# Two transformer layers, then a modulated recurrent and attention block with MLP

A Trainium2 kernel in Tile, and a series of changes to it. Each change is traced through the code, then its result is given.

The kernel keeps the activations feature-major in `self.h` and runs two layers of FFN, mixing, FFN and `ple`, then a second block with a recurrent branch, three-branch attention and an MLP. `load` brings each weight block through a `ws` tile by DMA and splits it into a high and a low F32R half, and `mm3` adds three TensorE products into a `ps` tile, one of eight PSUM banks. ScalarE and VectorE evacuate the banks, with some elementwise work on GpSimd. A `Norm` postpones its reciprocal root and broadcast by counting `tick` calls, and `use` queues work until its tile exists. All waits between engines and all slot releases come from Tile, which derives them from each tile's accesses in code order.

## The inputs

The reference program's inputs, by name, type and shape:

~~~text
x: float32 [1, 512, 1024]
p: float32 [2, 1, 512, 256]
positions: int32 [1, 512]
ffn1_norm: float32 [2, 1024]
ffn1_w_gu: float32 [2, 1024, 5632]
ffn1_w_down: float32 [2, 2816, 1024]
mix_norm: float32 [2, 1024]
w_in: float32 [2, 1024, 4288]
conv_w: float32 [2, 3, 512]
w_conv_out: float32 [2, 512, 1024]
q_norm: float32 [2, 384]
kv_norm: float32 [2, 256]
w_uq: float32 [2, 384, 1536]
w_ukv: float32 [2, 256, 2048]
w_mla_out: float32 [2, 1024, 1024]
w_o: float32 [2, 1024, 1024]
ffn2_norm: float32 [2, 1024]
ffn2_w_gu: float32 [2, 1024, 5632]
ffn2_w_down: float32 [2, 2816, 1024]
ple_norm: float32 [2, 1024]
w_ple_gate: float32 [2, 1024, 1024]
w_ple_proj: float32 [2, 256, 1024]
final_norm: float32 [1024]
c_2: float32 [1, 1024]
ada_w_2: float32 [1, 1024, 6144]
ada_b_2: float32 [1, 6144]
pre_norm_mix_2: float32 [1, 1024]
w_in_2: float32 [1, 1024, 2328]
conv_w_2: float32 [1, 4, 512]
conv_b_2: float32 [1, 512]
lru_wa_2: float32 [1, 8, 64, 64]
lru_ba_2: float32 [1, 512]
lru_wx_2: float32 [1, 8, 64, 64]
lru_bx_2: float32 [1, 512]
lru_lambda_2: float32 [1, 512]
cmp_pos_k_2: float32 [1, 32, 64]
cmp_w1_k_2: float32 [1, 2048, 256]
cmp_w2_k_2: float32 [1, 256, 64]
cmp_pos_v_2: float32 [1, 32, 64]
cmp_w1_v_2: float32 [1, 2048, 256]
cmp_w2_v_2: float32 [1, 256, 64]
norm_rnn_out_2: float32 [1, 512]
norm_att_out_2: float32 [1, 512]
w_out_2: float32 [1, 1024, 1024]
post_norm_mix_2: float32 [1, 1024]
pre_norm_mlp_2: float32 [1, 1024]
w_ff1_2: float32 [1, 1024, 4096]
w_ff2_2: float32 [1, 4096, 1024]
post_norm_mlp_2: float32 [1, 1024]
~~~

## The kernel

This version passes the check below. Parts that the changes do not touch are left out, as marked.

~~~python
from contextlib import ExitStack
import numpy as np
import concourse.bass as bass
import concourse.tile as tile
from concourse import mybir
F32 = mybir.dt.float32
F32R = mybir.dt.float32r
I32 = mybir.dt.int32
AF = mybir.ActivationFunctionType
ALU = mybir.AluOpType
AX = mybir.AxisListType
T = 512
NT = T // 128
D = 1024
KD = D // 128
EPS = 1e-6
NEG = -1e30
FF = 2816
FF_PARTS = ((0, 6), (6, 6), (12, 5), (17, 5))
HEADS = 8
SCALE = 192 ** -0.5
WCH = 1024
_VEC = [
# ... lines 24 to 36 left out
NVEC = _o
class Norm:
    def __init__(self, k, acc, n, at=(1, 2)):
        self.k, self.acc, self.n, self.tile, self.wait = k, acc, n, None, []
        k.after(at[0], self.first)
        k.after(at[1], self.second)
    def first(self):
        self.r = self.k.rstd(self.acc, self.n)
    def second(self):
        self.tile = self.k.bcast(self.r)
        for f in self.wait:
            f(self.tile)
    def use(self, f):
        if self.tile is None:
            self.wait.append(f)
        else:
            f(self.tile)
class Kern:
    def __init__(self, tc, nc, es, a):
        self.tc, self.nc, self.a, self.es = tc, nc, a, es
        self.sb = es.enter_context(tc.tile_pool(name="sb", bufs=1))
        self.pp = es.enter_context(tc.tile_pool(name="pp", bufs=8, space=bass.MemoryType.PSUM))
        self.n = 0
        self.todo = []
        one = lambda shape, dt, name: self.sb.tile(shape, dt, name=name)
# ... lines 62 to 71 left out
    def after(self, n, f):
        self.todo.append([n, f])
    def tick(self):
        for e in self.todo:
            e[0] -= 1
        now = [e for e in self.todo if e[0] <= 0]
        self.todo = [e for e in self.todo if e[0] > 0]
        for e in now:
            e[1]()
    def nm(self, s):
        self.n += 1
        return f"{s}{self.n}"
    def t(self, w=T):
        x = self.sb.tile([128, T], F32, name=self.nm("t"), tag="t", bufs=4)
        return x if w == T else x[:, :w]
    def ps(self):
        return self.pp.tile([128, T], F32, name=self.nm("ps"), tag="ps")
    def small(self, w=NT, tag="sm", bufs=24):
        return self.sb.tile([128, w], F32, name=self.nm(tag), tag=f"{tag}{w}", bufs=bufs)
    def pair(self):
        return tuple(self.sb.tile([128, T], F32R, name=self.nm("pt"), tag="pt" + s, bufs=4) for s in ("h", "l"))
    def v(self, name, j=0):
        o = VOFF[name] + j
        return self.vec[:, o : o + 1]
    def split(self, src, hi, lo, scale=None, eng=None):
        nc = self.nc
        if scale is None:
            nc.scalar.activation(hi, src, AF.Copy)
            (eng or nc.vector).tensor_tensor(lo, src, hi.bitcast(F32), op=ALU.subtract)
        else:
            nc.scalar.activation(hi, src, AF.Copy, scale=scale)
            nc.vector.scalar_tensor_tensor(lo, src, scale, hi.bitcast(F32), op0=ALU.mult, op1=ALU.subtract)
    def load(self, ap, pieces=1, eng=None):
        n = ap.shape[-1]
        nc = self.nc
        s = self.sb.tile([128, WCH], F32, name=self.nm("ws"), tag="ws", bufs=2)
        m = n // pieces
        for i in range(0, n, m):
            nc.sync.dma_start(s[:, i : i + m], ap[:, i : i + m])
        hi = self.sb.tile([128, WCH], F32R, name=self.nm("wh"), tag="wh", bufs=3)
        lo = self.sb.tile([128, WCH], F32R, name=self.nm("wl"), tag="wl", bufs=3)
        for i in range(0, n, m):
            self.split(s[:, i : i + m], hi[:, i : i + m], lo[:, i : i + m], eng=eng)
        return hi, lo
    def mm3(self, out, L, R, start, stop):
        mm = self.nc.tensor.matmul
        mm(out, L[0], R[0], start=start, stop=False)
        mm(out, L[0], R[1], start=False, stop=False)
        mm(out, L[1], R[0], start=False, stop=stop)
    def gemm(self, out, w, off, x, nk, k0=0, ks=None, first=True, last=True):
        ks = list(range(nk)) if ks is None else ks
        for i, k in enumerate(ks):
            s = slice(off + k * 128, off + k * 128 + 128)
            self.mm3(out, (w[0][:, s], w[1][:, s]), (x[0][:, k0 + k], x[1][:, k0 + k]),
                     first and i == 0, last and i == len(ks) - 1)
        self.tick()
    def sums(self, acc):
        nc = self.nc
        ps = self.ps()
        for b in range(NT):
            nc.tensor.matmul(ps[:, b : b + 1], acc[:, b * 128 : b * 128 + 128], self.ones[:, :1], start=True, stop=True)
        return ps[:, :NT]
    def rstd(self, acc, n):
        v = self.small()
        self.nc.vector.tensor_scalar(v, self.sums(acc), 1.0 / n, EPS, op0=ALU.mult, op1=ALU.add)
        return self.rsqrt(v)
# ... lines 138 to 148 left out
    def bcast(self, r):
        nc = self.nc
        d = self.t()
        for b in range(NT):
            nc.vector.tensor_scalar(d[:, b * 128 : b * 128 + 128], self.ident, r[:, b : b + 1], None, op0=ALU.mult)
        ps = self.ps()
        nc.tensor.matmul(ps, self.ones, d, start=True, stop=True)
        o = self.sb.tile([128, T], F32, name=self.nm("rb"), tag="rb", bufs=2)
        nc.scalar.activation(o, ps, AF.Copy)
        return o
    def turned(self, P, order):
        nc = self.nc
        res = {}
        for ks in order:
            ps, m, o = self.ps(), self.pair(), 0
            for k in ks:
                for b in range(k, NT):
                    off = 128 * (b * (b + 1) // 2) + k * 128
                    nc.tensor.transpose(ps[:, o + (b - k) * 128 : o + (b - k) * 128 + 128], P[:, off : off + 128],
                                        self.ident)
                n = T - k * 128
                res[k] = tuple(z[:, o : o + n] for z in m)
                o += n
            self.split(ps[:, :o], *(z[:, :o] for z in m))
        return [res[k] for k in range(NT)]
    def score_tiles(self):
        a, b, c = self.ps(), self.ps(), self.ps()
        return [b[:, 384:], c[:, :256], b[:, :384], a]
    def sq_add(self, acc, src, first):
        nc = self.nc
        if first:
            nc.scalar.activation(acc, src, AF.Square)
        else:
            s = self.t()
            nc.scalar.activation(s, src, AF.Square)
            nc.gpsimd.tensor_tensor(acc, acc, s, op=ALU.add)
    def acc(self):
        return self.sb.tile([128, T], F32, name=self.nm("acc"), tag="acc", bufs=2)
    def prep(self, gname, alt=False):
        acc = self.acc()
        if alt:
            x = tuple(self.b1.tile([128, KD, T], F32R, name=self.nm("x"), tag=tag) for tag in ("mg", "gm"))
        else:
            x = (self.xh, self.xl)
        def operand(j):
            self.split(self.h[:, j], x[0][:, j], x[1][:, j], self.v(gname, j))
        def square(j):
            self.sq_add(acc, self.h[:, j], j == 0)
        def f(j):
            operand(j)
            square(j)
# ... lines 200 to 231 left out
        def evac(i, s, ps, rb):
            tt = self.t()
            nc.vector.tensor_tensor(tt, ps, rb, op=ALU.mult)
            if s == 0:
                sg[i] = self.t()
                nc.scalar.activation(sg[i], tt, AF.Silu)
            else:
                nc.vector.tensor_tensor(tt, sg.pop(i), tt, op=ALU.mult)
                self.split(tt, self.hh[:, i], self.hl[:, i])
# ... lines 241 to 257 left out
    def stack(self, src, dst, scale):
        nc = self.nc
        nc.scalar.activation(dst[0:64], src, AF.Copy, scale=scale)
        nc.vector.scalar_tensor_tensor(dst[64:128], src, scale, dst[0:64].bitcast(F32), op0=ALU.mult, op1=ALU.subtract)
# ... lines 262 to 271 left out
    def mix(self, l, rb, nxt):
# ... lines 273 to 277 left out
        def latent(i, ps, r):
            nc.vector.tensor_tensor(qc[:, i], ps, r, op=ALU.mult)
            self.sq_add(accs[i >= 2], qc[:, i], i in (0, 2))
        def latent_norm(i0, ni, name, r):
            for i in range(ni):
                nc.vector.scalar_tensor_tensor(qc[:, i0 + i], qc[:, i0 + i], self.v(f"{name}{l}", i), r,
                                               op0=ALU.mult, op1=ALU.mult)
                self.split(qc[:, i0 + i], self.hh[:, i0 + i], self.hl[:, i0 + i])
        def key_rope(ps, r):
            kr = self.t()
            nc.vector.tensor_tensor(kr, ps, r, op=ALU.mult)
            self.split(self.rope(kr), self.hh[:, 5], self.hl[:, 5])
# ... lines 290 to 300 left out
        for j in range(4):
            tt = []
            for s in range(3):
# ... lines 304 to 317 left out
                elif s == 2:
                    nc.gpsimd.tensor_tensor(o, o, tt[1], op=ALU.mult)
                tt.append(o)
            by.append(self.pair())
            self.split(tt[2], *by[-1])
        mg = self.b1.tile([128, KD, T], F32, name=self.nm("mg"), tag="mg")
        gm = self.b1.tile([128, KD, T], F32, name=self.nm("gm"), tag="gm")
        wc = None
        for j in range(KD):
            for s, dst in enumerate((mg, gm)):
                w = self.load(win[l, 18 + 2 * j + s])
                ps = self.ps()
                self.gemm(ps, w, 0, x, KD)
                nc.vector.tensor_tensor(dst[:, j], ps, rb.tile, op=ALU.mult)
                nc.scalar.activation(dst[:, j], dst[:, j], AF.Sigmoid)
            if j % 2 == 0:
                wc = self.load(a["w_conv_out"][l, j // 2])
            ps = self.ps()
            for k in range(4):
                o = (j % 2) * 512 + k * 128
                self.mm3(ps, (wc[0][:, o : o + 128], wc[1][:, o : o + 128]), by[k], k == 0, k == 3)
            nc.vector.tensor_tensor(mg[:, j], ps, mg[:, j], op=ALU.mult)
        early = []
        def fill():
            for j in range(2):
                w, ps = self.load(a["w_mla_out"][l, j]), self.ps()
                self.gemm(ps, w, 0, x, KD, ks=range(6), last=False)
                early.append((w, ps))
        self.attention(l, fill)
        merged = []
        for j in range(KD):
            if early:
                w, ps = early.pop(0)
                self.gemm(ps, w, 0, x, KD, ks=(6, 7), first=False)
            else:
                w, ps = self.load(a["w_mla_out"][l, j]), self.ps()
                self.gemm(ps, w, 0, x, KD)
            nc.vector.tensor_tensor(gm[:, j], ps, gm[:, j], op=ALU.mult)
            nc.gpsimd.tensor_tensor(gm[:, j], mg[:, j], gm[:, j], op=ALU.add)
            if j < 6:
                m = (self.hh[:, j], self.hl[:, j])
            else:
                m = self.pair()
            self.split(gm[:, j], *m)
            merged.append(m)
        for j in range(KD):
            w = self.load(a["w_o"][l, j])
            ps = self.ps()
            for k in range(KD):
# ... lines 367 to 370 left out
    def ple(self, l, rb, nxt):
        nc, a = self.nc, self.a
        pt = []
        for k in range(2):
            s = self.t()
            nc.sync.dma_start(s, a["p"][l, :, k])
            m = self.pair()
            self.split(s, *m)
            pt.append(m)
        def evac(j, ps, pp, r):
            g = self.t()
            nc.vector.tensor_tensor(g, ps, r, op=ALU.mult)
            nc.scalar.activation(g, g, AF.Sigmoid)
            nc.vector.tensor_tensor(g, g, pp, op=ALU.mult)
            nc.vector.tensor_tensor(self.h[:, j], self.h[:, j], g, op=ALU.add)
            nxt(j)
        wp = None
        for j in range(KD):
            w = self.load(a["w_ple_gate"][l, j])
            ps = self.ps()
            self.gemm(ps, w, 0, (self.xh, self.xl), KD)
            if j % 4 == 0:
                wp = self.load(a["w_ple_proj"][l, j // 4])
            pp = self.ps()
            for k in range(2):
                o = (j % 4) * 256 + k * 128
                self.mm3(pp, (wp[0][:, o : o + 128], wp[1][:, o : o + 128]), pt[k], k == 0, k == 1)
            rb.use(lambda r, j=j, ps=ps, pp=pp: evac(j, ps, pp, r))
    def attention(self, l, fill):
        nc, a, sb = self.nc, self.a, self.sb
        NB = NT
        xq = lambda k: (self.hh[:, 2 + k], self.hl[:, 2 + k])
        xkv = lambda k: (self.hh[:, k], self.hl[:, k])
        two = lambda tag, bufs=1, w=T: tuple(
            self.b1.tile([128, w], F32R, name=self.nm(tag), tag=tag + s, bufs=bufs) for s in ("h", "l"))
        st = {}
        def weights(p):
            w = a["w_uq"][l, p]
            st["w", p] = self.load(w[:, 768:]), self.load(w[:, :768]), self.load(a["w_ukv"][l, p])
        def rope(p):
            w = st["w", p][0]
            ps = self.ps()
            for k in range(3):
                s = slice(k * 128, k * 128 + 128)
                self.mm3(ps, (w[0][:, s], w[1][:, s]), xq(k), k == 0, k == 2)
            st["t", p] = self.rope(ps)
            rope_stack(2 * p)
        def rope_stack(h):
            st["qr", h] = self.b1.tile([128, T], F32R, name=self.nm("qr"), tag=f"qr{h % 2}")
            self.stack(st["t", h // 2][(h % 2) * 64 : (h % 2) * 64 + 64], st["qr", h], SCALE)
        def qk(h):
            p, o = divmod(h, 2)
            _, wq, wk = st["w", p]
            ps = self.ps()
# ... lines 425 to 436 left out
        def vproj(p):
            wk = st["w", p][2]
            V = tuple(self.b1.tile([128, NB, 256], F32R, name=self.nm("V"), tag="V" + s) for s in ("h", "l"))
            for b2 in range(2):
                ps = self.ps()
                for b in (2 * b2, 2 * b2 + 1):
                    o = ps[:, (b % 2) * 256 : (b % 2) * 256 + 256]
                    for k in range(2):
                        s = slice(512 + k * 256, 768 + k * 256)
                        X = tuple(z[:, b * 128 : b * 128 + 128] for z in xkv(k))
# ... lines 447 to 450 left out
        def scores(h):
            q, kk = st[h]
            qr = st["qr", h]
            P = st["P", h] = self.pbuf[:, (h % 2) * 1280 : (h % 2) * 1280 + 1280]
            tiles = self.score_tiles()
            sums, parts, off = self.small(), {}, 0
            for b in range(NT):
                parts[b] = P[:, off : off + b * 128 + 128]
                off += b * 128 + 128
            for b in (3, 2, 0, 1):
                n = (b + 1) * 128
                c = slice(n - 128, n)
                ps, p = tiles[b], parts[b]
                self.mm3(ps, (q[0][:, c], q[1][:, c]), (kk[0][:, :n], kk[1][:, :n]), True, False)
                nc.tensor.matmul(ps, qr[:, c], self.hh[:, 5, :n], start=False, stop=False)
                nc.tensor.matmul(ps, qr[:, c], self.hl[:, 5, :n], start=False, stop=True)
                nc.vector.memset(ps[0:64, n - 64 : n], NEG)
                m = self.small(1)
                nc.vector.tensor_reduce(m, ps, axis=AX.X, op=ALU.max, negate=True)
                nc.scalar.activation(p, ps, AF.Exp, bias=m, accum_out=sums[:, b : b + 1])
            nc.vector.reciprocal(sums, sums)
            for b in range(NT):
                nc.vector.tensor_scalar(parts[b], parts[b], sums[:, b : b + 1], None, op0=ALU.mult)
        def turn(h):
            st["pt", h] = self.turned(st["P", h], ((0,), (1, 3), (2,)))
        def av(h):
            V = st["V"]
            o = self.ps()
            c = slice((h % 2) * 128, (h % 2) * 128 + 128)
            pt = st["pt", h]
            for k in (0, 1, 3, 2):
                self.mm3(o[:, k * 128 :], (V[0][:, k, c], V[1][:, k, c]), pt[k], k == 0, k == 2)
            self.split(o, self.xh[:, h], self.xl[:, h])
# ... lines 484 to 487 left out
        for h in range(HEADS):
            scores(h)
            if h % 2 and h + 1 < HEADS:
                rope_stack(h + 2)
            if h:
# ... lines 493 to 505 left out
    def block1(self, upto=99):
        with self.tc.tile_pool(name="b1", bufs=1) as self.b1:
            return self._block1(upto)
    def _block1(self, upto):
        nc = self.nc
        self.pbuf = self.b1.tile([128, 5 * T], F32, name="pbuf")
        self.cos = self.b1.tile([128, T], F32, name="cos")
        self.sin = self.b1.tile([128, T], F32, name="sin")
        f = self.prep("ffn1_norm0")
        x = self.a["x"]
        nc.sync.dma_start(self.h[:, 0], x[:, 0])
        w0 = self.load(self.a["ffn1_gu"][0, 0, 0], 4)
        nc.sync.dma_start(self.h[:, 1:3], x[:, 1:3])
        nc.sync.dma_start(self.h[:, 3:5], x[:, 3:5])
        nc.sync.dma_start(self.h[:, 5:], x[:, 5:])
        nc.gpsimd.dma_start(self.ident, self.a["ident"])
        for j in range(KD):
            f.operand(j)
# ... lines 524 to 526 left out
        for l in range(2):
            for step, gname in (("ffn1", f"mix_norm{l}"), ("mix", f"ffn2_norm{l}"), ("ffn2", f"ple_norm{l}"),
# ... lines 529 to 532 left out
                extra = ()
                if l == 1 and step == "ffn2":
                    extra = self.mod_steps()
                f = self.fin_prep() if gname == "final_norm" else self.prep(gname, alt=step == "ple")
# ... lines 537 to 541 left out
                    self.ffn(l, step, x, rb, f, extra, w0 if n == 0 else None)
                n += 1
                if n == upto:
                    break
            if n == upto:
                break
        return f
    def mod_steps(self):
        nc, a = self.nc, self.a
        sc = self.pbuf[:, :D]
        mod = self.mod = self.sb.tile([128, 48], F32, name="mod")
        self.gv = self.sb.tile([128, 4, KD], F32, name="gv")
        def begin():
            nc.sync.dma_start(sc, a["c"].to_broadcast([128, D]))
            nc.scalar.activation(sc, sc, AF.Silu)
        stage = {}
        def step(m):
            q, i = divmod(m, 4)
            if i == 0:
                w = stage[0] = self.b1.tile([128, 4, D], F32, name=self.nm("ad"), tag=("mg", "gm")[q % 2])
                nc.sync.dma_start(w, a["ada_w"][q])
            w = stage[0][:, i]
            nc.vector.scalar_tensor_tensor(w, w, 1.0, sc, op0=ALU.mult, op1=ALU.mult, accum_out=mod[:, m : m + 1])
        def end():
            vs = lambda n, c: self.vec[:, VOFF[n] : VOFF[n] + c]
            nc.vector.tensor_tensor(mod, mod, vs("ada_b", 48), op=ALU.add)
            for i, (o, n) in enumerate(((8, "pre_mix"), (16, "post_mix"), (32, "pre_mlp"), (40, "post_mlp"))):
                nc.vector.scalar_tensor_tensor(self.gv[:, i], mod[:, o : o + 8], 1.0, vs(n, 8),
                                               op0=ALU.add, op1=ALU.mult)
            self.lru_decay()
        return [begin] + [(lambda m=m: step(m)) for m in range(48)] + [end]
    def lru_decay(self):
        nc = self.nc
        ts, tt, stt = nc.vector.tensor_scalar, nc.vector.tensor_tensor, nc.vector.scalar_tensor_tensor
        lam = self.vec[:, VOFF["lru_lam"] : VOFF["lru_lam"] + 4]
        self.sp4 = self.sb.tile([128, 4], F32, name="sp4")
        self.sp8 = self.sb.tile([128, 4], F32, name="sp8")
        x, n, r, p, e, z, z2, b = (self.small(tag="lr", bufs=8) for _ in range(8))
        stt(x, lam, -1.0, lam, op0=ALU.mult, op1=ALU.min)
        ts(x, x, -87.0, None, op0=ALU.max)
        ts(n, x, float(1.0 / np.log(2.0)), 12582912.0, op0=ALU.mult, op1=ALU.add)
        ts(n, n, -12582912.0, None, op0=ALU.add)
        c1 = 0.693359375
        stt(r, n, -c1, x, op0=ALU.mult, op1=ALU.add)
        stt(r, n, float(c1 - np.log(2.0)), r, op0=ALU.mult, op1=ALU.add)
        fact = 5040.0
        ts(p, r, 1.0 / fact, None, op0=ALU.mult)
# ... lines 589 to 605 left out
    def fin_prep(self):
        acc, acc2 = self.acc(), self.acc()
        def f(j):
            self.sq_add(acc, self.h[:, j], j == 0)
            self.nc.vector.tensor_scalar(self.h[:, j], self.h[:, j], self.v("final_norm", j), None, op0=ALU.mult)
            self.sq_add(acc2, self.h[:, j], j == 0)
        f.acc, f.acc2 = acc, acc2
        return f
    def modulate(self, rb, gi, sh):
        nc = self.nc
        for j in range(KD):
            t = self.t()
            nc.vector.tensor_tensor(t, self.h[:, j], rb, op=ALU.mult)
            nc.vector.tensor_scalar(t, t, self.gv[:, gi, j : j + 1], self.mod[:, sh + j : sh + j + 1],
                                    op0=ALU.mult, op1=ALU.add)
            self.split(t, self.xh[:, j], self.xl[:, j])
    def gelu2(self, src, t):
        nc = self.nc
        nc.scalar.activation(t, src, AF.Square)
        nc.vector.tensor_scalar(t, t, 0.044715, 1.0, op0=ALU.mult, op1=ALU.add)
        nc.vector.tensor_tensor(t, t, src, op=ALU.mult)
        nc.scalar.activation(t, t, AF.Tanh, scale=float(np.sqrt(2.0 / np.pi)))
        nc.vector.scalar_tensor_tensor(t, t, 1.0, src, op0=ALU.add, op1=ALU.mult)
        return t
    def block2(self, f, out):
# ... lines 631 to 642 left out
        def x2():
            b1 = self.bcast(r1)
            for j in range(KD):
                nc.gpsimd.tensor_tensor(self.h[:, j], self.h[:, j], b1, op=ALU.mult)
        self.after(8, x2)
        with self.tc.tile_pool(name="b2", bufs=1) as self.b2:
# ... lines 649 to 653 left out
    def mixer(self):
# ... lines 655 to 657 left out
        dist = b2.tile([128, T], F32, name="dist")
        nc.sync.dma_start(dist, a["dist"])
        bc = b2.tile([128, 2, T], F32, name="bc")
        nc.sync.dma_start(bc, a["dist_c"])
        def zt(i):
            w = self.load(a["w_in2"][i], eng=nc.gpsimd if i % 2 else None)
            ps = self.ps()
            self.gemm(ps, w, 0, x, KD)
            return ps
        xc = b2.tile([128, 4, T], F32, name="xc")
        pbuf = b2.tile([128, 3 * 1280], F32, name="pbuf2")
# ... lines 669 to 679 left out
        V = b2.tile([128, NT, 4, 128], F32R, name="Vp")
        gates = b2.tile([128, NT, 24], F32, name="gates")
# ... lines 682 to 696 left out
        for br in range(2):
            ps = zt(6 + br)
            hidden(0, br)
            for g in range(2):
                i, gs = br * 2 + g, slice(g * 64, g * 64 + 64)
                self.split(ps[gs], self.hh[gs, i], self.hl[gs, i])
                for z in (self.hh, self.hl):
                    nc.sync.dma_start(z[64 - g * 64 : 128 - g * 64, i].bitcast(F32), z[gs, i].bitcast(F32))
        Q = b2.tile([128, 8, T], F32R, name="Qs", tag="Q")
        for i in range(4):
            ps = zt(8 + i)
            hidden(*((0, 2), (0, 3), (1, 0), (1, 1))[i])
            for g in range(2):
                self.stack(ps[g * 64 : g * 64 + 64], Q[:, g * 4 + i], 0.125)
        wv = [self.load(a["w_v2"][:, i * 840 : min(i * 840 + 840, 2240)]) for i in range(3)]
        for b in range(NT):
            ps = self.ps()
# ... lines 714 to 723 left out
        tiny = b2.tile([128, 1], F32, name="tiny")
# ... lines 725 to 733 left out
        for j in range(4):
            p, w = sg[:, j], self.t()
            nc.vector.scalar_tensor_tensor(w, p, 2.0, p, op0=ALU.subtract, op1=ALU.mult)
            nc.scalar.activation(w, w, AF.Sqrt, scale=-1.0, bias=tiny)
            nc.gpsimd.tensor_tensor(xc[:, j], xc[:, j], w, op=ALU.mult)
            nc.vector.tensor_scalar(p, p, -1.0, 1.0, op0=ALU.mult, op1=ALU.add)
            nc.vector.tensor_tensor_scan(xc[:, j], p, xc[:, j], 0.0, op0=ALU.mult, op1=ALU.add)
        P, st = {}, {"p": 0}
        def cmp_scores(g):
            ps = self.ps()
            for hh in range(4):
                for b in range(NT):
                    o = ps[:, (b * 4 + hh) * 32 : (b * 4 + hh) * 32 + 32]
                    q = Q[:, g * 4 + hh, b * 128 : b * 128 + 128]
                    mm(o, q, kc[0][:, g * 32 : g * 32 + 32], start=True, stop=False)
                    mm(o, q, kc[1][:, g * 32 : g * 32 + 32], start=False, stop=True)
            t = b2.tile([128, T], F32, name=self.nm("cs"), tag="cs", bufs=2)
            t3 = t.rearrange("p (i n) -> p i n", n=32)
            nc.vector.tensor_tensor(t, ps, bc[:, g], op=ALU.add)
            m, s = self.small(16, bufs=6), self.small(16, bufs=6)
            nc.vector.tensor_reduce(m, t3, axis=AX.X, op=ALU.max)
            bro = lambda v: v.unsqueeze(2).to_broadcast([128, 16, 32])
            nc.vector.tensor_tensor(t3, t3, bro(m), op=ALU.subtract)
            nc.scalar.activation(t, t, AF.Exp)
            nc.vector.tensor_reduce(s, t3, axis=AX.X, op=ALU.add)
            nc.vector.reciprocal(s, s)
            s3 = s.rearrange("p (b h) -> p b h", h=4)
            nc.vector.tensor_tensor(s3, s3, gates[:, :, g * 4 : g * 4 + 4], op=ALU.mult)
            nc.vector.tensor_tensor(t3, t3, bro(s), op=ALU.mult)
            st["c", g] = t
        def cmp_turn(g):
            t, pt = st["c", g], self.ps()
            for b in range(NT):
                c = slice(b * 128, b * 128 + 128)
                nc.tensor.transpose(pt[:, c], t[:, c], self.ident)
            self.split(pt, self.hh[:, 4 + g], self.hl[:, 4 + g])
        def alibi(h):
            st["bias", h] = b2.tile([128, T], F32, name=self.nm("bias"), tag="bias", bufs=2)
            nc.vector.tensor_scalar(st["bias", h], dist, float(2.0 ** -(h + 1)), None, op0=ALU.mult)
        def scores(h, br):
            g = h // 4
            bias = st["bias", h]
            P[h, br] = pbuf[:, st["p"] * 1280 : st["p"] * 1280 + 1280]
            st["p"] = (st["p"] + 1) % 3
            f, parts, off = self.small(), {}, 0
            for b in range(NT):
                parts[b] = P[h, br][:, off : off + b * 128 + 128]
                off += b * 128 + 128
            tiles = self.score_tiles()
            for b in (3, 2, 0, 1):
                n = b * 128 + 128
                q = Q[:, h, n - 128 : n]
                ps, p = tiles[b], parts[b]
                mm(ps, q, self.hh[:, br * 2 + g, :n], start=True, stop=False)
                mm(ps, q, self.hl[:, br * 2 + g, :n], start=False, stop=True)
                m = self.small(1)
                nc.vector.tensor_tensor_reduce(out=p, in0=ps, in1=bias[:, 512 - n :], scale=-1.0,
                                               scalar=3e38, op0=ALU.add, op1=ALU.min, accum_out=m)
                nc.scalar.activation(p, p, AF.Exp, bias=m, scale=-1.0, accum_out=f[:, b : b + 1])
            nc.vector.reciprocal(f, f)
            nc.vector.tensor_tensor(f, f, gates[:, :, (1 + br) * 8 + h], op=ALU.mult)
            for b in (3, 2, 1, 0):
                p = parts[b]
                if b > 1:
                    nc.gpsimd.tensor_tensor(p, p, f[:, b : b + 1].to_broadcast([128, b * 128 + 128]), op=ALU.mult)
                else:
                    nc.vector.tensor_scalar(p, p, f[:, b : b + 1], None, op0=ALU.mult)
        att = {}
        def turn_p(h, br):
            st["pt", h, br] = self.turned(P[h, br], ((0,), (1, 3), (2,)))
        def av(h, br):
            g, i = divmod(h, 4)
            if br == 0:
                st["o"] = self.ps()
            o = st["o"]
            pt = st["pt", h, br]
            for k in (0, 1, 3, 2):
                for z in range(2):
                    mm(o[:, k * 128 :], V[:, k, br * 2 + g], pt[k][z], start=br + k + z == 0, stop=False)
            if br == 0:
                return
            mm(o, vc[:, g, i], self.hh[:, 4 + g], start=False, stop=False)
            mm(o, vc[:, g, i], self.hl[:, 4 + g], start=False, stop=True)
            if i not in att:
                att[i] = self.t()
            t = self.t()
            nc.scalar.activation(t[:64], o[64:], AF.Copy)
            nc.vector.tensor_tensor(att[i][g * 64 : g * 64 + 64], o[:64], t[:64], op=ALU.add)
            if g == 1:
                self.split(att[i], self.xh[:, 4 + i], self.xl[:, 4 + i], self.v("norm_att", i))
                self.sq_add(acc_a, att[i], i == 0)
        def gate(j):
            ps = zt(12 + j)
            t = self.gelu2(ps, self.t())
            nc.vector.scalar_tensor_tensor(xc[:, j], t, 0.5, xc[:, j], op0=ALU.mult, op1=ALU.mult)
            self.sq_add(acc_r, xc[:, j], j == 0)
        def rnn_out(r):
            for j in range(4):
                nc.vector.scalar_tensor_tensor(xc[:, j], xc[:, j], self.v("norm_rnn", j), r, op0=ALU.mult, op1=ALU.mult)
                self.split(xc[:, j], self.xh[:, j], self.xl[:, j])
        units = [(h, br) for h in (0, 4, 1, 5, 2, 6, 3, 7) for br in range(2)]
        acc_r = self.acc()
        alibi(units[0][0])
        gate(0)
        hidden(1, 2)
        turn(0)
        gate(1)
        hidden(1, 3)
        second(0)
        scores(*units[0])
        gate(2)
        cmp_scores(0)
        turn(1)
        scores(*units[1])
        alibi(units[2][0])
        gate(3)
        cmp_scores(1)
        second(1)
        acc_a = self.acc()
        Norm(self, acc_r, 512, (2, 4)).use(rnn_out)
        y = self.y = [xc[:, j] for j in range(4)]
        half = self.out_half(a["w_out2"][0], 0, lambda j, ps: nc.scalar.activation(y[j], ps, AF.Copy))
        for n in range(2, 16):
            turn_p(*units[n - 2])
            scores(*units[n])
            if n < 4:
                cmp_turn(n - 2)
            if n % 2 and n < 15:
                alibi(units[n + 1][0])
            self.tick()
            av(*units[n - 2])
            if n in (7, 9, 11, 13):
                half(1)
        yq = b2.tile([128, 4, T], F32, name="yq", tag="Q")
        y.extend(yq[:, j] for j in range(4))
        half(1)
        turn_p(*units[14])
        half(1)
        av(*units[14])
        turn_p(*units[15])
        half(1)
        av(*units[15])
# ... lines 876 to 878 left out
        def fin(j, ps, r):
            t = self.t()
            nc.vector.tensor_tensor(t, ps, r, op=ALU.mult)
            nc.vector.tensor_tensor(y[j], y[j], t, op=ALU.add)
            self.sq_add(acc, y[j], j == 0)
        self.out_half(a["w_out2"][1], 4, lambda j, ps: na.use(lambda r: fin(j, ps, r)))(KD)
    def out_half(self, wa, k0, f):
        st = [0, None]
        def go(n):
            for _ in range(n):
                j = st[0]
                if j % 2 == 0:
                    st[1] = self.load(wa[j // 2])
                ps = self.ps()
                self.gemm(ps, st[1], (j % 2) * 512, (self.xh, self.xl), 4, k0=k0)
                f(j, ps)
                st[0] += 1
        return go
# ... lines 897 to 915 left out
    def compress(self, blk):
        nc, a, b2 = self.nc, self.a, self.b2
        kc = tuple(b2.tile([128, 64], F32R, name="kc" + s) for s in ("h", "l"))
        vc = b2.tile([128, 2, 4, 128], F32R, name="vc")
        nc.vector.memset(vc.bitcast(F32), 0.0)
        st = {}
        def hidden(kv, c):
            if c == 0:
                st["ps", kv] = self.ps()[:64, :256]
            ps = st["ps", kv]
            w = self.load(a["cmp_w1"][kv, c])
            for jj in range(4):
                j = c * 4 + jj
                m = blk[kv][j // 8]
                s = slice((j % 8) * 64, (j % 8) * 64 + 64)
                ws = slice(jj * 256, jj * 256 + 256)
                self.mm3(ps, (m[0][:, s], m[1][:, s]), (w[0][:, ws], w[1][:, ws]), j == 0, j == 15)
            if c < 3:
                return
            hid = b2.tile([64, 256], F32, name=self.nm("hid"), tag="hid", bufs=1)
# ... lines 936 to 949 left out
        def second(kv):
            m = st["m", kv]
            w2 = self.load(a["cmp_w2"][kv])
            if kv == 0:
                ps = self.ps()[:, :64]
                for k in range(2):
                    self.mm3(ps, tuple(z[:, k * 128 : k * 128 + 128] for z in w2),
                             tuple(z[:, k * 64 : k * 64 + 64] for z in m), k == 0, k == 1)
                self.split(ps, *kc)
                return
            for g in range(2):
                ps = self.ps()[:, :64]
                for k in range(2):
                    s = slice((k * 2 + g) * 128, (k * 2 + g) * 128 + 128)
                    self.mm3(ps, (m[0][:, s], m[1][:, s]), tuple(z[:, k * 128 : k * 128 + 64] for z in w2),
                             k == 0, k == 1)
                for i in range(4):
                    r = slice(i * 32, i * 32 + 32)
                    self.split(ps[r], vc[r, g, i, :64], vc[r, g, i, 64:])
# ... lines 969 to 984 left out
    def mlp(self):
        nc, a = self.nc, self.a
        y2 = self.b2.tile([128, KD, T], F32, name="y2", tag="Q")
# ... lines 988 to 991 left out
        for part, ni in enumerate(parts):
            for i in range(ni):
                w = self.load(a["w_ff1"][i0 + i])
                ps = self.ps()
                self.gemm(ps, w, 0, (self.xh, self.xl), KD)
                t = self.t()
                nc.scalar.activation(t, ps, AF.Relu)
                nc.vector.tensor_tensor(t, t, ps, op=ALU.mult)
                self.split(t, self.hh[:, i], self.hl[:, i])
            for j in range(KD):
                w = self.load(a["w_ff2"][j][:, i0 * 128 : (i0 + ni) * 128])
                ps = self.ps()
                self.gemm(ps, w, 0, (self.hh, self.hl), ni)
                if part == 0:
                    nc.scalar.activation(y[j], ps, AF.Copy)
# ... lines 1007 to 1011 left out
def layout(inp):
    g = {k: np.asarray(v) for k, v in inp.items()}
    o = {}
    def cols(w, idx=None):
        k, n = w.shape
        return w.reshape(k // 128, 128, n // 128, 128).transpose(2, 1, 0, 3).reshape(n // 128, 128, k)
    def group(c, m):
        n, p, k = c.shape
        return c.reshape(n // m, m, p, k).transpose(0, 2, 1, 3).reshape(n // m, p, m * k)
    feat = lambda v: v.reshape(-1, 128).T
    o["x"] = g["x"][0].T.reshape(KD, 128, T).transpose(1, 0, 2)
    o["p"] = g["p"][:, 0].transpose(0, 2, 1).reshape(2, 2, 128, T).transpose(0, 2, 1, 3)
    o["positions"] = g["positions"].reshape(1, T)
    for w in ("ffn1", "ffn2"):
        gu = g[f"{w}_w_gu"]
# ... lines 1027 to 1030 left out
    for m in g["w_in"]:
        b, c, v, q, kv, kr, gc, gm = (m[:, s[i] : s[i + 1]] for i in range(8))
        parts = [cols(kv), cols(q), cols(np.concatenate([kr, kr], 1)),
                 np.stack([cols(c), cols(v), cols(b)], 1).reshape(12, 128, D),
                 np.stack([cols(gc), cols(gm)], 1).reshape(16, 128, D)]
        win.append(np.concatenate(parts))
    o["w_in"] = np.stack(win)
    o["w_conv_out"] = np.stack([group(cols(m), 2) for m in g["w_conv_out"]])
    o["w_mla_out"] = np.stack([cols(m) for m in g["w_mla_out"]])
    o["w_o"] = np.stack([cols(m) for m in g["w_o"]])
    o["w_ple_gate"] = np.stack([cols(m) for m in g["w_ple_gate"]])
    o["w_ple_proj"] = np.stack([group(cols(m), 4) for m in g["w_ple_proj"]])
    uq, ukv = [], []
    for m, n in zip(g["w_uq"], g["w_ukv"]):
        q = m.reshape(384, HEADS, 192)
        kv = n.reshape(256, HEADS, 256)
        for p in range(4):
            hs = slice(2 * p, 2 * p + 2)
            nope = group(cols(q[:, hs, :128].reshape(384, 256)), 2)[0]
            rope = cols(q[:, hs, 128:].reshape(384, 128))[0]
            uq.append(np.concatenate([nope, rope], 1))
            kn = group(cols(kv[:, hs, :128].reshape(256, 256)), 2)[0]
            vv = kv[:, hs, 128:].reshape(2, 128, 256).transpose(1, 0, 2).reshape(128, 512)
            ukv.append(np.concatenate([kn, vv], 1))
    o["w_uq"] = np.stack(uq).reshape(2, 4, 128, 1152)
    o["w_ukv"] = np.stack(ukv).reshape(2, 4, 128, 1024)
    inv = (10000.0 ** (-np.arange(0, 64, 2) / 64)).astype(np.float32)
    vecs = {"inv_freq": np.tile(inv, 4)[:, None],
            "rope_sign": np.tile(np.repeat(np.float32([1, -1]), 32), 2)[:, None],
            "final_norm": feat(g["final_norm"])}
    for l in range(2):
        for n in ("ffn1_norm", "mix_norm", "ffn2_norm", "ple_norm", "q_norm", "kv_norm"):
            vecs[f"{n}{l}"] = feat(g[n][l])
        vecs[f"conv_w{l}"] = feat(g["conv_w"][l].reshape(-1))
    b = {n[:-2]: v for n, v in g.items() if n.endswith("_2")}
    perm = np.concatenate([np.arange(64) + 64 * (gr * 4 + i) for i in range(4) for gr in range(2)])
    o["c"] = b["c"]
    o["ada_w"] = b["ada_w"][0].T.reshape(12, 4, 128, D).transpose(0, 2, 1, 3)
    z = np.cumsum([0, 512, 512, 512] + [128] * 6 + [24])
    gr, xr, q, kc, vc, ks, vs, kw, vw, gt = (b["w_in"][0][:, z[i] : z[i + 1]] for i in range(10))
    o["w_in2"] = np.concatenate([cols(m) for m in (xr, kc, vc, ks, kw, q[:, perm], gr)])
    o["w_v2"] = np.concatenate([vs, vw, gt], 1).reshape(8, 128, 280).transpose(1, 0, 2).reshape(128, 2240)
    lw = np.zeros((128, 2, 4, 128), np.float32)
    for i, n in enumerate(("lru_wa", "lru_wx")):
        for k in range(8):
            r = slice((k % 2) * 64, (k % 2) * 64 + 64)
            lw[r, i, k // 2, r] = b[n][0, k]
    o["w_lru"] = lw.reshape(128, 1024)
    o["cmp_w1"] = np.stack([b[n][0].reshape(4, 4, 128, 256).transpose(0, 2, 1, 3).reshape(4, 128, 1024)
                            for n in ("cmp_w1_k", "cmp_w1_v")])
    wk, wv = (b[n][0].reshape(2, 128, 64).transpose(1, 0, 2) for n in ("cmp_w2_k", "cmp_w2_v"))
    o["cmp_w2"] = np.stack([np.concatenate([w, w], 2).reshape(128, 256) for w in (wk, wv)])
    wo = b["w_out"][0]
    o["w_out2"] = np.stack([group(cols(wo[:512]), 2), group(cols(wo[512:][perm]), 2)])
# ... lines 1085 to 1087 left out
    dd = qi + 384 - np.arange(T)[None]
    o["dist"] = np.where(dd >= 0, -dd, NEG).astype(np.float32)
    t = np.arange(NT)[None, :] * 128 + qi
    n = np.arange(32)
    dc = t[:, :, None] - (16 * n + 31)
    dc = np.where((dc >= 0) & (n < 31), -dc.astype(np.float64), NEG)
    sl = 2.0 ** -np.arange(1.0, 9.0).reshape(2, 4)
    o["dist_c"] = (dc[:, None, :, None] * sl[:, None, :, None]).astype(np.float32).reshape(128, 2, T)
    for n in ("ada_b", "conv_b", "lru_ba", "lru_bx"):
        vecs[n] = feat(b[n][0])
    vecs["lru_lam"] = feat(b["lru_lambda"][0])
    vecs["conv_w"] = feat(b["conv_w"][0].reshape(-1))
    vecs["pre_mix"], vecs["post_mix"] = feat(b["pre_norm_mix"][0]), feat(b["post_norm_mix"][0])
    vecs["pre_mlp"], vecs["post_mlp"] = feat(b["pre_norm_mlp"][0]), feat(b["post_norm_mlp"][0])
    vecs["norm_rnn"], vecs["norm_att"] = feat(b["norm_rnn_out"][0]), feat(b["norm_att_out"][0][perm])
    vecs["cmp_ok"] = (t >= 31).astype(np.float32)
    for n in ("k", "v"):
        vecs[f"pos_{n}"] = b[f"cmp_pos_{n}"][0].reshape(16, 2, 64).transpose(1, 2, 0).reshape(128, 16)
    o["vec"] = np.concatenate([vecs[n] for n, _ in _VEC], 1)
    o["ident"] = np.eye(128, dtype=np.float32)
    return {k: np.ascontiguousarray(v) for k, v in o.items()}
def kernel(**inputs):
    import concourse.bacc as bacc
    from concourse.bass_utils import run_bass_kernel_spmd
    nc = bacc.Bacc("TRN2", target_bir_lowering=False, num_devices=1)
    arrays, args = {}, {}
    for n, v in layout(inputs).items():
        arrays[f"in_{n}_dram"] = v
        args[n] = nc.dram_tensor(f"in_{n}_dram", v.shape, mybir.dt.from_np(v.dtype), kind="ExternalInput").ap()
    out = nc.dram_tensor("out_0_dram", (128, KD, T), F32, kind="ExternalOutput").ap()
# ... lines 1118 to 1121 left out
    y = r.results[0]["out_0_dram"]
    return np.ascontiguousarray(y.transpose(2, 1, 0).reshape(1, T, D))
~~~

## The check

Each version is built for the chip and then run in the instruction-level simulator with its race detector on. The run must end, and the outputs must be finite and agree with the reference within bounds. A version can fail by a data race (a PSUM bank conflict among them), a semaphore race, a deadlock, NaN or inf, wrong values, a read of memory that it has not written, or a refusal by the build. The simulator fills memory that was never written with NaN and refuses most reads of bytes that still belong to an earlier tile. Tile gives a tile its slot at its first write; tiles of one tag take their slots in the order in which the code first writes them, while other ready work may be reordered; a deadlock over slots is found when the kernel is built.

## Change 1, to the kernel above

~~~diff
--- before.py
+++ after.py
@@ -386,15 +386,15 @@
             nxt(j)
         wp = None
         for j in range(KD):
-            w = self.load(a["w_ple_gate"][l, j])
-            ps = self.ps()
-            self.gemm(ps, w, 0, (self.xh, self.xl), KD)
             if j % 4 == 0:
                 wp = self.load(a["w_ple_proj"][l, j // 4])
             pp = self.ps()
             for k in range(2):
                 o = (j % 4) * 256 + k * 128
                 self.mm3(pp, (wp[0][:, o : o + 128], wp[1][:, o : o + 128]), pt[k], k == 0, k == 1)
+            w = self.load(a["w_ple_gate"][l, j])
+            ps = self.ps()
+            self.gemm(ps, w, 0, (self.xh, self.xl), KD)
             rb.use(lambda r, j=j, ps=ps, pp=pp: evac(j, ps, pp, r))
     def attention(self, l, fill):
         nc, a, sb = self.nc, self.a, self.sb
@@ -554,13 +554,9 @@
         def begin():
             nc.sync.dma_start(sc, a["c"].to_broadcast([128, D]))
             nc.scalar.activation(sc, sc, AF.Silu)
-        stage = {}
         def step(m):
-            q, i = divmod(m, 4)
-            if i == 0:
-                w = stage[0] = self.b1.tile([128, 4, D], F32, name=self.nm("ad"), tag=("mg", "gm")[q % 2])
-                nc.sync.dma_start(w, a["ada_w"][q])
-            w = stage[0][:, i]
+            w = self.sb.tile([128, WCH], F32, name=self.nm("ws"), tag="ws", bufs=2)[:, :D]
+            nc.sync.dma_start(w, a["ada_w"][m])
             nc.vector.scalar_tensor_tensor(w, w, 1.0, sc, op0=ALU.mult, op1=ALU.mult, accum_out=mod[:, m : m + 1])
         def end():
             vs = lambda n, c: self.vec[:, VOFF[n] : VOFF[n] + c]
@@ -769,7 +765,7 @@
             self.split(pt, self.hh[:, 4 + g], self.hl[:, 4 + g])
         def alibi(h):
             st["bias", h] = b2.tile([128, T], F32, name=self.nm("bias"), tag="bias", bufs=2)
-            nc.vector.tensor_scalar(st["bias", h], dist, float(2.0 ** -(h + 1)), None, op0=ALU.mult)
+            nc.gpsimd.tensor_scalar(st["bias", h], dist, float(2.0 ** -(h + 1)), None, op0=ALU.mult)
         def scores(h, br):
             g = h // 4
             bias = st["bias", h]
@@ -794,26 +790,27 @@
             nc.vector.tensor_tensor(f, f, gates[:, :, (1 + br) * 8 + h], op=ALU.mult)
             for b in (3, 2, 1, 0):
                 p = parts[b]
-                if b > 1:
+                if br:
                     nc.gpsimd.tensor_tensor(p, p, f[:, b : b + 1].to_broadcast([128, b * 128 + 128]), op=ALU.mult)
                 else:
                     nc.vector.tensor_scalar(p, p, f[:, b : b + 1], None, op0=ALU.mult)
         att = {}
         def turn_p(h, br):
-            st["pt", h, br] = self.turned(P[h, br], ((0,), (1, 3), (2,)))
+            st["pt", h, br] = self.turned(P[h, br], ((2,), (1, 3), (0,)))
         def av(h, br):
             g, i = divmod(h, 4)
             if br == 0:
                 st["o"] = self.ps()
+                mm(st["o"], vc[:, g, i], self.hh[:, 4 + g], start=True, stop=False)
+                mm(st["o"], vc[:, g, i], self.hl[:, 4 + g], start=False, stop=False)
             o = st["o"]
             pt = st["pt", h, br]
-            for k in (0, 1, 3, 2):
+            for k in (2, 1, 3, 0):
                 for z in range(2):
-                    mm(o[:, k * 128 :], V[:, k, br * 2 + g], pt[k][z], start=br + k + z == 0, stop=False)
+                    mm(o[:, k * 128 :], V[:, k, br * 2 + g], pt[k][z], start=False,
+                       stop=br == 1 and k == 0 and z == 1)
             if br == 0:
                 return
-            mm(o, vc[:, g, i], self.hh[:, 4 + g], start=False, stop=False)
-            mm(o, vc[:, g, i], self.hl[:, 4 + g], start=False, stop=True)
             if i not in att:
                 att[i] = self.t()
             t = self.t()
@@ -849,6 +846,8 @@
         gate(3)
         cmp_scores(1)
         second(1)
+        cmp_turn(0)
+        cmp_turn(1)
         acc_a = self.acc()
         Norm(self, acc_r, 512, (2, 4)).use(rnn_out)
         y = self.y = [xc[:, j] for j in range(4)]
@@ -856,8 +855,6 @@
         for n in range(2, 16):
             turn_p(*units[n - 2])
             scores(*units[n])
-            if n < 4:
-                cmp_turn(n - 2)
             if n % 2 and n < 15:
                 alibi(units[n + 1][0])
             self.tick()
@@ -1065,7 +1062,7 @@
     b = {n[:-2]: v for n, v in g.items() if n.endswith("_2")}
     perm = np.concatenate([np.arange(64) + 64 * (gr * 4 + i) for i in range(4) for gr in range(2)])
     o["c"] = b["c"]
-    o["ada_w"] = b["ada_w"][0].T.reshape(12, 4, 128, D).transpose(0, 2, 1, 3)
+    o["ada_w"] = b["ada_w"][0].T.reshape(48, 128, D)
     z = np.cumsum([0, 512, 512, 512] + [128] * 6 + [24])
     gr, xr, q, kc, vc, ks, vs, kw, vw, gt = (b["w_in"][0][:, z[i] : z[i + 1]] for i in range(10))
     o["w_in2"] = np.concatenate([cols(m) for m in (xr, kc, vc, ks, kw, q[:, perm], gr)])
~~~

This reorders the loads in `ple`, passes `ada_w` block by block through `ws`, moves some scaling to GpSimd, calls `cmp_turn` before the loop, and reverses the group order in `turn_p` and, to match, in `av`. Two things are to be checked: whether `av`'s opening `vc` matmul starts every column of `o` that later matmuls add to, and whether each `ws` tile holds block `m` when `step(m)` reads it.

`o` is a `ps` tile of 512 fp32 columns, one full bank. `vc[:, g, i]` has 128 columns and `self.hh[:, 4 + g]` has T = 512, so the `start=True` matmul writes all of `o`. By the Trainium skill's page "PSUM — Partial Sum Buffer", matmuls without that flag add where the written bits are set, so the second `vc` matmul and eight `V` matmuls per `br` accumulate. Both `cmp_turn` calls follow `cmp_scores(1)` and `second(1)` and precede `av(*units[0])` at n = 2, so both operands are written.

`reshape(48, 128, D)` puts row 128m + p in block m, partition p, as `reshape(12, 4, 128, D)` did with m = 4q + i. D equals `WCH`, so the DMA fills the tile that `step(m)` then reads. A `ws` slot is released by its own tile's reader, which waits for no later `ws` tile.

The new GpSimd operands, `p`, `f`, `dist` and `bias`, lie in SBUF. In `ple`, `wp` holds one of three `wh` and `wl` slots while each `w` passes through the other two.

Verdict: it passes the check.

Result: the version passed the check.

## Change 2, to the kernel above

~~~diff
--- before.py
+++ after.py
@@ -800,7 +800,7 @@
                     nc.vector.tensor_scalar(p, p, f[:, b : b + 1], None, op0=ALU.mult)
         att = {}
         def turn_p(h, br):
-            st["pt", h, br] = self.turned(P[h, br], ((0,), (1, 3), (2,)))
+            st["pt", h, br] = self.turned(P[h, br], ((2,), (1, 3), (0,)))
         def av(h, br):
             g, i = divmod(h, 4)
             if br == 0:
~~~

This makes `turn_p` ask `turned` for key blocks 2, then 1 and 3, then 0, while `av` still reads 0, 1, 3, 2. Two things are to be checked: whether the four `pt` slots can be released and refilled without a circular wait under the two orders, and whether `res[k]` still gives `av` the columns of block `k`.

`pair` draws from `pth` and `ptl` with `bufs=4`. One `turned` call now writes three pairs in the order block 2, blocks 1 and 3, block 0. `av` for that unit reads block 0 first and block 2 last, so all three must be held together; three fit in four slots. The following `turn_p` puts its first pair in the fourth slot, and its second and third wait for the earlier `av`. That `av` needs its three finished pairs, `V`, at `br` = 1 also `vc` and the slices that an earlier `cmp_turn` filled, and `o`, which is first written in `ps` before the three `ps` tiles of the following `turned`. Nothing it needs stands behind the waiting splits, so the slots are released.

Inside `turned`, `o` restarts at 0 for each group. Group (2,) gives `res[2]` columns 0 to 255. Group (1, 3) gives `res[1]` columns 0 to 383 and `res[3]` columns 384 to 511. Group (0,) gives `res[0]` all 512. The return is `[res[k] for k in range(NT)]`, indexed by block, so `pt[k]` has width 512 - 128k, the width of `o[:, k * 128 :]`.

Verdict: it passes the check.

Result: the version passed the check.

## Change 3, to the kernel above

~~~diff
--- before.py
+++ after.py
@@ -769,7 +769,7 @@
             self.split(pt, self.hh[:, 4 + g], self.hl[:, 4 + g])
         def alibi(h):
             st["bias", h] = b2.tile([128, T], F32, name=self.nm("bias"), tag="bias", bufs=2)
-            nc.vector.tensor_scalar(st["bias", h], dist, float(2.0 ** -(h + 1)), None, op0=ALU.mult)
+            nc.gpsimd.tensor_scalar(st["bias", h], dist, float(2.0 ** -(h + 1)), None, op0=ALU.mult)
         def scores(h, br):
             g = h // 4
             bias = st["bias", h]
~~~

This moves the multiplication in `alibi` that fills the `bias` tile from VectorE to GpSimd. Two things are to be checked: whether GpSimd can reach both operands, `dist` and `bias`, in the memory where they lie, and whether every `scores` read of `bias` comes after the GpSimd write and before its slot is reused.

`dist` is a `b2` tile filled by `nc.sync.dma_start(dist, a["dist"])`, and `bias` is a `b2` tile of tag `bias`; `b2` is opened with no PSUM space, so both lie in SBUF. The Trainium skill's page "GPSIMD Engine Reference" bars that engine from PSUM, and has each core work on its own 16 partitions, which suits an elementwise product. The factor `2.0 ** -(h + 1)` is a power of two, so it scales each entry exactly.

`scores` fetches `st["bias", h]` and reads it in four `tensor_tensor_reduce` calls, once for each `br`: eight VectorE reads per head. `alibi` is called ahead of both, and the tile's write and reads give Tile the wait between the engines. With `bufs=2`, the third tile, asked for at n = 3, takes the slot of units 0 and 1. Their last read is in `scores(*units[1])`, ahead in the code, and it waits for nothing that follows this write. The same two-head distance holds for the five tiles that follow.

Verdict: it passes the check.

Result: the version passed the check.
